# A change to a kernel

A Trainium2 kernel in Tile. Each change is traced through the code before it is run; then its result is given, and at the end why.

## The inputs

From the reference program:

~~~python
D_MODEL = 1024
BATCH = 1
SEQ = 256
DEPTH = 2
CTX_LEN = 256
GRID_W = 64
N_EVEN = (DEPTH + 1) // 2
N_ODD = DEPTH // 2
RMS_EPS = 1e-6
ADA_STD = 0.5 * D_MODEL ** -0.5
A_HEADS = 4
A_DK = 128
A_DV = 128
A_CHUNK = 64
A_WIDTH = A_HEADS * A_DV
B_GROUPS = 4
B_CH = 128
B_CHUNK = 128
B_WIDTH = B_GROUPS * B_CH
MIX_WIDTH = A_WIDTH + B_WIDTH
EVEN_IN = 3 * A_HEADS * A_DK + 2 * A_WIDTH + 2 * B_WIDTH
C_HEADS = 8
C_NOPE = 128
C_ROPE = 64
C_V = 128
C_QRANK = 384
C_KVRANK = 256
C_IN = C_QRANK + C_KVRANK + C_ROPE
Q_BLOCK = 128
ROPE_THETA = 10000.0
ATTN_SCALE = (C_NOPE + C_ROPE) ** -0.5
M_GROUPS = 4
M_PER_GROUP = 8
M_EXPERTS = M_GROUPS * M_PER_GROUP
M_TOPK = 2
M_FF = 512
M_ROWS = 256
kernel_name = 'hybrid_hgrn2_gmlp_mla_hmoe_dit'
_drawn_inputs = setup_inputs
def setup_inputs(seed: int = 0) -> dict:
    key = jax.random.key(seed)
    ks = iter(jax.random.split(key, 32))
    nrm = lambda shape, s: jax.random.normal(next(ks), shape, jnp.float32) * s
    gain = lambda shape: 1.0 + nrm(shape, 0.01)
    D = D_MODEL
    return {
        'x': nrm((BATCH, SEQ, D), 1.0),
        'c': nrm((BATCH, D), 1.0),
        'ctx': nrm((BATCH, CTX_LEN, D), 1.0),
        'c_ctx': nrm((D,), 1.0),
        'ada_w': nrm((DEPTH, D, 6 * D), ADA_STD),
        'ada_b': nrm((DEPTH, 6 * D), 0.01),
        'norm_mix_g': gain((DEPTH, D)),
        'norm_ffn_g': gain((DEPTH, D)),
        'ev_w_in': nrm((N_EVEN, D, EVEN_IN), D ** -0.5),
        'ev_lb_logits': nrm((N_EVEN + 1, A_HEADS * A_DK), 0.1),
        'ev_onorm_g': gain((N_EVEN, A_DV)),
        'ev_sgu_g': gain((N_EVEN, B_WIDTH)),
        'ev_w_s': nrm((N_EVEN, B_GROUPS, B_CHUNK, B_CHUNK), B_CHUNK ** -0.5),
        'ev_b_s': 1.0 + nrm((N_EVEN, B_GROUPS, B_CHUNK), 0.01),
        'ev_w_out': nrm((N_EVEN, MIX_WIDTH, D), MIX_WIDTH ** -0.5),
        'od_w_in': nrm((N_ODD, D, C_IN), D ** -0.5),
        'od_q_norm_g': gain((N_ODD, C_QRANK)),
        'od_w_uq': nrm((N_ODD, C_QRANK, C_HEADS * (C_NOPE + C_ROPE)), C_QRANK ** -0.5),
        'od_kv_norm_g': gain((N_ODD, C_KVRANK)),
        'od_w_ukv': nrm((N_ODD, C_KVRANK, C_HEADS * (C_NOPE + C_V)), C_KVRANK ** -0.5),
        'od_w_out': nrm((N_ODD, C_HEADS * C_V, D), (C_HEADS * C_V) ** -0.5),
        'moe_w_r1': nrm((DEPTH, D, M_GROUPS), D ** -0.5),
        'moe_b_r1': nrm((DEPTH, M_GROUPS), 0.01),
        'moe_w_r2': nrm((DEPTH, M_GROUPS, D, M_PER_GROUP), D ** -0.5),
        'moe_b_r2': nrm((DEPTH, M_GROUPS, M_PER_GROUP), 0.01),
        'moe_w_gu': nrm((DEPTH, M_EXPERTS, D, 2 * M_FF), D ** -0.5),
        'moe_w_dn': nrm((DEPTH, M_EXPERTS, M_FF, D), M_FF ** -0.5),
        'final_g': gain((D,)),
    }
def setup_inputs(seed=0):
    import zlib
    import numpy as np
    out = dict(_drawn_inputs(seed))
    spreads = {}
    factors = {'ctx': 2.858,
     'ada_b': 3.233,
     'norm_mix_g': 6.736,
     'norm_ffn_g': 5.628,
     'ev_lb_logits': 3.142,
     'ev_onorm_g': 8.0,
     'ev_sgu_g': 8.0,
     'ev_b_s': 8.0,
     'od_q_norm_g': 22.312,
     'od_kv_norm_g': 37.821,
     'moe_b_r1': 7.78,
     'moe_b_r2': 8.0,
     'final_g': 38.539}
    for name, (base, spread) in spreads.items():
        noise = np.random.default_rng([zlib.crc32(name.encode()), seed]).standard_normal(out[name].shape)
        drawn = base * np.exp(spread * noise) if base else spread * noise
        out[name] = __import__('jax').numpy.asarray(drawn.astype(out[name].dtype))
    for name, factor in factors.items():
        out[name] = (out[name] * factor).astype(out[name].dtype)
    return out
~~~

## The kernel

This version passes the check below. Parts that the changes do not touch are left out, as marked.

~~~python
from contextlib import ExitStack
import concourse.bass as bass
import concourse.tile as tile
from concourse import mybir
F32 = mybir.dt.float32
BF = mybir.dt.bfloat16
F32R = mybir.dt.float32r
I32 = mybir.dt.int32
AF = mybir.ActivationFunctionType
OP = mybir.AluOpType
AX = mybir.AxisListType
PSUM = bass.MemoryType.PSUM
DRAM = bass.MemoryType.DRAM
D = 1024
EPS = 1e-6
KC = 8
# ... lines 17 to 20 left out
def body(ctx, tc, I, out, dbg=None, stop=None):
    nc = tc.nc
    dbg = dbg or {}
    def open_wxa(l, n):
        wst = ExitStack()
        return wst, [wst.enter_context(tc.tile_pool(name=f"wxa{l}", bufs=n, side="right", reuse_waits="tile"))] * n
    consts = ctx.enter_context(tc.tile_pool(name="consts", bufs=1))
    wpa = ctx.enter_context(tc.tile_pool(name="wpa", bufs=2))
    wpb = ctx.enter_context(tc.tile_pool(name="wpb", bufs=2))
    dram = ctx.enter_context(tc.tile_pool(name="dram", bufs=1, space=DRAM))
    sm = ctx.enter_context(tc.tile_pool(name="sm", bufs=2))
    mm = nc.tensor.matmul
    tp = nc.tensor.transpose
    act = nc.scalar.activation
    V = nc.vector
# ... lines 36 to 39 left out
    xcp = ctx.enter_context(tc.tile_pool(name="xcp", bufs=1, reuse_waits="tile"))
    xx, xctx = consts.tile([128, 2, D], F32, name="xx"), xcp.tile([128, 2, D], F32, name="w")
    xs = [xx[:, 0], xx[:, 1], xctx[:, 0], xctx[:, 1]]
    for t in range(4):
        src = I["x"][0] if t < 2 else I["ctx"][0]
        nc.sync.dma_start(xs[t], src[(t % 2) * 128:(t % 2 + 1) * 128, :])
    iota = consts.tile([128, 128], F32, name="iota")
    nc.gpsimd.iota(iota, pattern=[[1, 128]], base=1, channel_multiplier=0, allow_small_or_imprecise_dtypes=True)
    ident = consts.tile([128, 128], F32, name="ident")
    nc.gpsimd.iota(ident, pattern=[[1, 128]], base=0, channel_multiplier=-1, allow_small_or_imprecise_dtypes=True)
    before = consts.tile([128, 128], BF, name="before")
    V.tensor_scalar(before, ident, 0.0, None, op0=OP.is_gt)
    V.tensor_scalar(ident, ident, 0.0, None, op0=OP.is_equal)
    ones = consts.tile([128, 128], BF, name="ones")
    V.memset(ones, 1.0)
    class Ps:
        def __init__(self, st, name, nacc, nbt, nad=0, ngu=0, ndn=0):
            self.pool = st.enter_context(tc.tile_pool(name=name, bufs=1, space=PSUM, reuse_waits="tile"))
            self.n = {"mm": nacc, "bt": nbt, "ad": nad, "gu": ngu, "dn": ndn}
        def __call__(self, tag, shape=(128, 512)):
            return self.pool.tile(list(shape), F32, name=tag, bufs=self.n[tag])
    def sigmoid_of(e, bound=True):
        if bound:
# ... lines 63 to 69 stand in the diff
        if base is None:
            V.tensor_scalar(v, ss, inv, EPS, op0=OP.mult, op1=OP.add)
        else:
# ... lines 73 to 78 stand in the diff
        V.tensor_tensor(y, y, a, op=OP.mult)
        return y
    def junk_of(n):
        return sm.tile([128, 512], BF, name="junk", bufs=1)[:, 0:n]
    def rstd_of(t, width, inv, junk=None):
        ss = sm.tile([128, 1], F32, name="ss", bufs=4)
        act(junk_of(width) if junk is None else junk, t, AF.Square, accum_out=ss)
        return rsqrt(ss, 1, inv)
    def split(src, H, L, eng=None):
        act(H, src, AF.Copy)
        (eng or V).tensor_tensor(L, src, H, op=OP.subtract)
    def mm3(out, lh, ll, rh, rl, start, stop):
        mm(out, lh, rh, start=start, stop=False, skip_group_check=True)
        mm(out, lh, rl, start=False, stop=False, skip_group_check=True)
        return mm(out, ll, rh, start=False, stop=stop, skip_group_check=True)
    def bcast_row(pool, src, n, name, eng=nc.scalar, **kw):
        t = pool.tile([128, n], F32, name=name, **kw)
        eng.dma_start(t, bass.AP(tensor=src.tensor, offset=src.offset, ap=[[0, 128], [1, n]]))
        return t
    def spread(dst, rows, Q, tag):
        for c in range(2):
            p = Q(tag, (128, 4, 128))
            for j in range(4):
                mm(p[:, j, :], ident[0:8, 4 * c + j, None].to_broadcast([8, 128]), rows, start=True, stop=True)
            act(dst[:, 512 * c:512 * c + 512], p.rearrange("p j n -> p (j n)"), AF.Copy)
    class Router:
        def __init__(self, l, NT, rs, cp, Q, eng=nc.gpsimd):
# ... lines 106 to 124 left out
            self.cm = rs.tile([128, NT, 32], F32, name="cm")
            self.wsel = rs.tile([128, NT, 32], F32, name="wsel")
            self.nb = rs.tile([128, 32], F32, name="nb")
            self.nx = rs.tile([128, 1], I32, name="nx")
            self.Mb = rs.tile([128, NT, 32], BF, name="Mb")
            self.lg = cp.tile([128, NT, 40], F32, name="lg")
            self.v0 = cp.tile([128, NT], F32, name="v0")
        def fold(self, cp):
            C, l = self.NT // 2, self.l
            col = cp.tile([128, C, 2, KC], F32, name="rcol")
            for c in range(C):
                nc.scalar.dma_start(col[:, c], mod[l, 3:5, c].rearrange("g (p k) -> p g k", k=KC))
            one = cp.tile([128, 128], F32, name="one")
            nc.gpsimd.memset(one, 1.0)
            self.wA, self.bS = [], []
            for c in range(C):
                wA = self.cp.tile([128, KC, 40], F32, name=f"wA{c}")
                s1 = cp.tile([128, 40], F32, name="s1")
                bS = self.cp.tile([128, 40], F32, name=f"bS{c}")
                V.tensor_tensor(wA, self.wr, col[:, c, 0, :, None].to_broadcast([128, KC, 40]), op=OP.mult)
                V.tensor_reduce(s1, wA.rearrange("p k e -> p e k"), axis=AX.X, op=OP.add)
                p = self.Q("bt")
                mm(p[:, 0:40], one, s1, start=True, stop=True)
                V.tensor_tensor(bS, p[:, 0:40], self.br, op=OP.add)
                V.tensor_tensor(wA, self.wr, col[:, c, 1, :, None].to_broadcast([128, KC, 40]), op=OP.mult)
                self.wA.append(wA)
                self.bS.append(bS)
        def half(self, t):
            ss = sm.tile([128, 1], F32, name="ss", bufs=4)
# ... lines 154 to 163 stand in the diff
                p = Q("bt", (128, 4, 128))
# ... lines 165 to 175 stand in the diff
                act(hs[:, 0, :], xs[t], AF.Identity, scale=rstd)
                V.scalar_tensor_tensor(hs[:, 1, :], xs[t], rstd, hs[:, 0, :], op0=OP.mult, op1=OP.subtract)
# ... lines 178 to 188 stand in the diff
                return cp.tile([128, NT] + shape, dt, name=f"{name}{t0}")
            def first_hot(x, m, name):
                q = small([5, 8], name)
                e = [128, 5 * NT, 8]
                x, m, qf = x.rearrange("p t g e -> p (t g) e"), m.rearrange("p t g -> p (t g)"), q.rearrange("p t g e -> p (t g) e")
                V.tensor_tensor(qf, x, m[:, :, None].to_broadcast(e), op=OP.is_equal)
                V.scalar_tensor_tensor(qf, qf, -16.0, self.io8[:, None, :].to_broadcast(e), op0=OP.mult, op1=OP.add)
                mn = small([5], name + "m").rearrange("p t g -> p (t g)")
                V.tensor_reduce(mn, qf, axis=AX.X, op=OP.min)
                V.tensor_tensor(qf, qf, mn[:, :, None].to_broadcast(e), op=OP.is_equal)
                return q
            fl = lambda x: x.rearrange("p t g e -> p (t g e)")
            x = lg.rearrange("p t (g e) -> p t g e", g=5)
            m1, m2, l3, hb = small([5], "m1"), small([5], "m2"), small([5, 8], "l3"), small([5, 8], "hb")
            V.tensor_reduce(m1, x, axis=AX.X, op=OP.max)
            h1 = first_hot(x, m1, "h1")
            V.scalar_tensor_tensor(fl(l3), fl(h1), -3.0e38, fl(x), op0=OP.mult, op1=OP.add)
            V.tensor_reduce(m2, l3, axis=AX.X, op=OP.max)
            h2 = first_hot(l3, m2, "h2")
            V.tensor_tensor(fl(hb), fl(h1), fl(h2), op=OP.add)
            Mb = self.Mb
            def chosen(dst, h):
                for i in range(NT):
# ... lines 212 to 246 stand in the diff
                mm(pc[:, 0:32], ones, self.Mb[:, u, :], start=u == 0, stop=u == self.NT - 1)
            nbm = cp.tile([128, 256], F32, name="hh", bufs=2).rearrange("p (e i) -> p e i", i=8)
            V.tensor_copy(nbm, pc[:, 0:32, None].to_broadcast([128, 32, 8]))
            V.tensor_tensor(nbm, nbm, self.thr[:, None, :].to_broadcast([128, 32, 8]), op=OP.is_gt)
            V.tensor_reduce(self.nb, nbm, axis=AX.X, op=OP.add)
            nxf = cp.tile([128, 1], F32, name="nxf")
            V.tensor_reduce(nxf, self.nb, axis=AX.X, op=OP.add)
            V.tensor_copy(self.nx, nxf)
    mark = {}
    def load(src, pool, eng=nc.sync):
        r = []
        for i in range(src.shape[0] // 512):
            w = pool.tile([128, 4, src.shape[1]], F32, name="w")
            mark["load"] = eng.dma_start(w, src[i * 512:(i + 1) * 512, :].rearrange("(k p) n -> p k n", p=128))
            r.append(w)
        return r
    mod = dram.tile([2, 6, 2, D], F32, name="mod")
    def even_layer(HL, main):
        pst = ExitStack()
        P = Ps(pst, "ps0", 4, 3, 1)
        W_in, W_out = I["ev_w_in"][0], I["ev_w_out"][0]
        rs = main.enter_context(tc.tile_pool(name="rs0", bufs=1, reuse_waits="tile"))
        ast = ExitStack()
        ap = ast.enter_context(tc.tile_pool(name="ada", bufs=1))
        with ExitStack() as st:
            ep = st.enter_context(tc.tile_pool(name="early", bufs=1))
            mp = st.enter_context(tc.tile_pool(name="mix0", bufs=1))
# ... lines 274 to 278 left out
            cst = ap.tile([128, KC, 32], F32, name="cst")
# ... lines 280 to 290 left out
            nc.gpsimd.iota(sbi, pattern=[[1, 24], [0, 2]], base=0, channel_multiplier=-1,
# ... lines 292 to 298 left out
            nc.gpsimd.iota(jp, pattern=[[1, 128]], base=0, channel_multiplier=-1, allow_small_or_imprecise_dtypes=True)
# ... lines 300 to 306 left out
            V.memset(gain, 0.0)
            gains = {(1, 1): 0, (0, 4): 1, (1, 4): 2}
            for (l, g), i in gains.items():
                src = I["norm_mix_g" if g == 1 else "norm_ffn_g"][l]
                for j in range(4):
                    nc.gpsimd.dma_start(gain[32 * j:32 * j + 2, i], bass.AP(tensor=src.tensor, offset=src.offset + j * 128,
                                                                            ap=[[0, 2], [512, 2], [1, 128]]))
            def ada_load(l, c, pool):
                return load(I["ada_w"][l][:, c * 512:(c + 1) * 512], pool, nc.gpsimd if l and c >= 12 else nc.sync)
# ... lines 316 to 333 stand in the diff
                    act(r, pa[:, 0:128], AF.Copy)
                for j in range(4):
                    nc.gpsimd.dma_start(mod[l, g, :, half * 512 + j * 128:half * 512 + (j + 1) * 128],
                                        r[32 * j:32 * j + 2, :])
            hH = [HL.tile([128, KC, 256], F32R, name=f"hH{c}") for c in range(2)]
            hL = [HL.tile([128, KC, 256], F32R, name=f"hL{c}") for c in range(2)]
            first, w0 = {}, []
            for hf in range(2):
                for g in range(2):
                    first[2 * g + hf] = ada_load(0, 2 * g + hf, wpb if (hf, g) == (1, 0) else rp)
                w0 += load(W_in[hf * 512:(hf + 1) * 512, 2048:2560], wpa)
            ahead = [w0]
# ... lines 346 to 348 left out
            dg0 = rp.tile([128, D], BF, name="sq", bufs=1)
            for t in range(4):
                V.tensor_scalar(dg[:, t, :], ident, rstd_of(xs[t], D, 1.0 / D, dg0), None, op0=OP.mult)
            for k in range(KC):
# ... lines 353 to 356 left out
                if k % 2:
                    act(raw[k], p, AF.Copy)
# ... lines 359 to 361 left out
            cols = [ep.tile([128, 2, 4, 2], F32, name=f"cols{hf}") for hf in range(2)]
            def first_cols(hf):
# ... lines 364 to 367 left out
                V.scalar_tensor_tensor(cols[hf][:, 1], cols[hf][:, 1], 1.0,
                                       gmix[:, 4 * hf:4 * hf + 4, None].to_broadcast([128, 4, 2]), op0=OP.add, op1=OP.mult)
            def modulated(k):
                if k % 4 == 0:
                    first_cols(k // 4)
                co = cols[k // 4][:, :, k % 4]
                for c in range(2):
# ... lines 375 to 377 left out
                    split(raw[k][:, cs_], hH[c][:, k, :], hL[c][:, k, :])
            def tok(a, k, t):
                return a[t // 2][:, k, (t % 2) * 128:(t % 2 + 1) * 128]
# ... lines 381 to 385 left out
                        nc.sync.dma_start(w[:, :, part, :],
                                          W_in[i * 512:(i + 1) * 512, part * 512 + h * 128:part * 512 + (h + 1) * 128]
                                          .rearrange("(k p) n -> p k n", p=128))
                    r.append(w)
                return r
            todo = [(0, c) for c in range(4, 12)] + [(1, c) for c in range(12)]
            adaq = []
            def ada_ahead(pool=wpb):
                if todo:
# ... lines 395 to 401 stand in the diff
                    ada_next()
                if k == 4 and nxt is not None:
                    ahead.append(nxt())
            def proj(aH, aL, nxt, pre=None):
                w = ahead.pop(0)
                acc = [P("mm") for _ in range(4)]
                for k in range(KC):
                    if pre is not None:
                        pre(k)
                    WH = mp.tile([128, 512], F32R, name="WH", bufs=4)
                    WL = mp.tile([128, 512], F32R, name="WL", bufs=4)
                    split(w[k // 4][:, k % 4, :], WH, WL)
                    for t in range(4):
                        mm3(acc[t], tok(aH, k, t), tok(aL, k, t), WH, WL, k == 0, k == KC - 1)
                    between(k, nxt, pre is not None)
                return acc
            def evac(t, dst, p):
                act(dst, p, AF.Copy) if t % 2 else V.tensor_copy(dst, p)
            ada_ahead()
            acc = proj(hH, hL, lambda: load_head(0, wpa), modulated)
            rst.close()
            gst = ExitStack()
            gp = gst.enter_context(tc.tile_pool(name="gla", bufs=1, side="right", reuse_waits="tile"))
            lb = gp.tile([128, 512], F32, name="lb")
            olb = gp.tile([128, 512], F32, name="olb")
            with tc.issue_after(mark["load"].ins):
# ... lines 428 to 435 left out
                R = Router(0, 4, rs, ap, P, nc.sync)
# ... lines 437 to 465 left out
            H = {}
            def head_proj(h, nxt):
                w = ahead.pop(0)
                acc = [P("mm") for _ in range(4)]
                for k in range(KC):
                    WH = mp.tile([128, 512], F32R, name="WH", bufs=4)
                    WL = mp.tile([128, 512], F32R, name="WL", bufs=4)
# ... lines 473 to 490 left out
            def gla(h):
                qT, f, v = H.pop(h)
                hs = slice(h * 128, (h + 1) * 128)
# ... lines 494 to 502 left out
                qd, kd, kt, S, dec = {}, {}, {}, {}, {}
# ... lines 504 to 540 left out
                for d in range(2):
                    S[d] = gp.tile([128, 7, 128], F32, name=f"S{d}")
# ... lines 543 to 564 left out
                ss = sm.tile([128, 8], F32, name="ssh", bufs=2)
                V.tensor_reduce(ss[:, 0:4], o2, axis=AX.X, op=OP.add)
                rstd = rsqrt(ss[:, 0:4], 4, 1.0 / 128)
# ... lines 568 to 574 left out
                a = vp.tile([128, 512], F32, name="ge", bufs=2)
# ... lines 576 to 581 left out
            cH, cL = [], []
# ... lines 583 to 602 left out
            acc = proj(hH, hL, lambda: load(W_in[:, 2560:3072], wpa))
# ... lines 604 to 606 left out
            for t in range(4):
# ... lines 608 to 613 left out
                rstd = rsqrt(mv[:, 1:2], 1, 1.0)
# ... lines 615 to 621 left out
            acc = proj(hH, hL, lambda: load(W_out[:, 0:512], wpa))
# ... lines 623 to 626 left out
            cH += [HL.tile([128, KC, 256], F32R, name=f"hH{c}") for c in range(2)]
            cL += [HL.tile([128, KC, 256], F32R, name=f"hL{c}") for c in range(2)]
# ... lines 629 to 637 left out
            acc0 = [P("mm") for _ in range(4)]
            for k in range(KC):
                cat_split(k)
                WH = mp.tile([128, 512], F32R, name="WH", bufs=4)
                WL = mp.tile([128, 512], F32R, name="WL", bufs=4)
                split(w[k // 4][:, k % 4, :], WH, WL)
                for t in range(4):
                    mm3(acc0[t], tok(cH, k, t), tok(cL, k, t), WH, WL, k == 0, k == KC - 1)
                if k in (1, 4) and adaq:
                    ada_next()
        with ExitStack() as st:
            cp = st.enter_context(tc.tile_pool(name="out0", bufs=1, reuse_waits="tile"))
            R.cp = R.hp = cp
            R.hn = "h2T"
            def residual(t, half, p):
                hs = slice(half * 512, (half + 1) * 512)
                if t % 2 == 0:
                    g_ = mod[0, 2, t // 2]
                    gates[half] = cp.tile([128, 512], F32, name="gate", bufs=2)
                    nc.scalar.dma_start(gates[half], bass.AP(tensor=g_.tensor, offset=g_.offset + half * 512,
                                                            ap=[[0, 128], [1, 512]]))
                y = cp.tile([128, 512], F32, name="ymix", bufs=2)
                V.tensor_tensor(y, p, gates[half], op=OP.mult)
                (V if half else nc.gpsimd).tensor_tensor(xs[t][:, hs], xs[t][:, hs], y, op=OP.add)
            gates = {}
            R.fold(cp)
# ... lines 664 to 688 stand in the diff
        pst.close()
        return wst, wxa, R
    def moe(R, wxa, nwb, out=None):
        l, NT, cm, wsel, nb, nx, hs = R.l, R.NT, R.cm, R.wsel, R.nb, R.nx, R.hs
        with ExitStack() as st:
            mo = st.enter_context(tc.tile_pool(name=f"moe{l}", bufs=1, reuse_waits="tile"))
            Q = Ps(st, f"psm{l}", 0, 1, 3, 2, 2)
            gate = [bcast_row(mo, mod[l, 5, c], D, f"gt{c}", eng=nc.gpsimd) for c in range(NT // 2)]
            if out is not None:
                fgr = mo.tile([8, 128], F32, name="fgr")
                nc.gpsimd.dma_start(fgr, I["final_g"].rearrange("(k p) -> k p", p=128))
            wxb = st.enter_context(tc.tile_pool(name=f"wxb{l}", bufs=nwb, reuse_waits="tile"))
            n_load = 6 * NE
            if l == 0:
                turn = [wpb] * 2 + [wpa] * 2 + wxa + [wxb] * nwb
                turn = [turn[(i - n_load) % len(turn)] for i in range(len(turn))]
            else:
                turn = [wpb] * 2 + [wpa] * 2 + wxa + [xcp] + [wxb] * nwb
            loads = []
            def load_to(n):
                for i in range(len(loads), min(n, n_load)):
                    p, j = divmod(i, 12)
                    e, j, src = (2 * p + j // 4, j % 4, I["moe_w_gu"]) if j < 8 else (2 * p + (j - 8) // 2, j % 2, I["moe_w_dn"])
                    w = turn[i % len(turn)].tile([128, 2, D], F32, name="w")
# ... lines 713 to 723 left out
            def onehots(places, io, name="P", bufs=1):
                a, n = places.shape[2], io.shape[1]
                P = mo.tile([128, NT, a * n], F32R, name=name, bufs=bufs)
# ... lines 727 to 738 left out
            def gather(P, xT, q0=0, q1=4):
                n = P.shape[2]
                m = 512 // n
                for cb in range(2 * q0 // m, 2 * q1 // m):
                    px = Q("ad", (128, m, n))
                    for j in range(m):
                        k = cb * m + j
                        for i in range(2 * NT):
                            t, part = divmod(i, 2)
                            mm(px[:, j, :], hs[t][:, part, 256 * (k // 2) + k % 2:256 * (k // 2) + 256:2], P[:, t, :],
                               start=i == 0, stop=i == 2 * NT - 1)
                    if R.mod is None:
                        if cb % 2:
                            act(xT[:, cb * m:cb * m + m], px, AF.Copy)
                        else:
                            V.tensor_copy(xT[:, cb * m:cb * m + m], px)
                        continue
                    for j in range(m):
                        k = cb * m + j
                        S, A = [R.mod[:, g, k:k + 1] for g in range(2)]
                        if j % 2:
                            act(xT[:, k], px[:, j], AF.Identity, scale=A, bias=S)
                        else:
                            V.tensor_scalar(xT[:, k], px[:, j], A, S, op0=OP.mult, op1=OP.add)
# ... lines 763 to 817 left out
            def finish(hT, w, PT, ws, fg, z):
                py = [Q("dn") for _ in range(2)]
                o_ = mo.tile([128, 2, D], F32, name="xT", bufs=1)
                o = [o_[:, t] for t in range(2)]
                v0 = mo.tile([128, 2], F32, name="v0")
# ... lines 823 to 834 left out
                for c in range(2):
# ... lines 836 to 842 left out
                    for t in range(2):
                        ss = sm.tile([128, 1], F32, name="ss", bufs=4)
# ... lines 845 to 849 left out
                        rstd = rsqrt(ss, 1, 1.0 / D, v0[:, t:t + 1])
# ... lines 851 to 897 left out
            def overflow(n):
                def small(shape, name, dt=F32):
                    return mo.tile([128] + shape, dt, name=name)
# ... lines 901 to 911 left out
                with tc.For_i(0, n, 1):
# ... lines 913 to 939 left out
                    P = onehots(cme, iota, "y0", 2)
                    xT = mo.tile([128, 8, 128], F32, name="y1", bufs=2)
# ... lines 942 to 950 left out
            def one_hots(g):
                return onehots(cm[:, :, 4 * g:4 * g + 4], iota[:, 0:CAP])
            def rows_tile():
                return mo.tile([128, 8, 256], F32, name="xT", bufs=1)
            def step(p):
                nonlocal xT, P
# ... lines 957 to 961 left out
                Pw = weigh(P, odd, wsel[:, :, 2 * p:2 * p + 2])
                if more:
                    P = one_hots((p + 1) // 2)
                end = p == last and out is not None
                h = [gate_up(xT, b, lambda j: w[j])]
                if end:
                    z = [[None] * 2 for _ in range(2)]
                    for c, t in ((0, 0), (0, 1), (1, 0)):
                        z[t][c] = Q("ad")
                        total(z[t][c], t, c, pend)
                    PT, ws = back(Pw)
                h.append(gate_up(xT, b + CAP, lambda j: w[4 + j]))
                n = 2 * NT
                if more:
                    xT = rows_tile()
                    gather(P, xT, 0, 3)
# ... lines 978 to 985 stand in the diff
                if end:
                    finish(hT, w[8:], PT, ws, fg, z)
                    return
                if more:
                    gather(P, xT, 3, 4)
                else:
                    combine(pend, n - 1, n)
                    pend.clear()
                PT, ws = back(Pw)
                if p < last:
                    gated = p == last - 1 and out is not None
# ... lines 997 to 1006 stand in the diff
                combine(pend)
                pend.clear()
            i = len(loads)
            while turn[i % len(turn)] is not wpa:
                i += 1
            load_to(i)
            n = nc.values_load(nx[0:1, 0:1], min_val=0, max_val=15)
            with tc.If(n > 0):
                overflow(n)
            with tc.manual_schedule(engines=pes):
                for p in range(MID[l] + 1, NP):
                    if p == last and out is not None:
                        fg = mo.tile([128, D], F32, name="y1", bufs=2)
                        spread(fg, fgr, Q, "bt")
                    step(p)
    def odd_layer(HL, main):
        rs = main.enter_context(tc.tile_pool(name="rs1", bufs=1, reuse_waits="tile"))
        with ExitStack() as st:
            lp = st.enter_context(tc.tile_pool(name="mla", bufs=1, reuse_waits="tile"))
            Q = Ps(st, "psa", 4, 4)
            R = Router(1, 2, rs, lp, Q)
            W_in = I["od_w_in"][0]
            wa, wb = load(W_in[:, 0:384], wpa), load(W_in[:, 384:704], wpb)
            cs = lp.tile([128, 2, 2, 128], F32, name="cs")
            nc.gpsimd.dma_start(cs, I["rope"].rearrange("(t p) a n -> p t a n", p=128))
            rows = lp.tile([37, 128], F32, name="mrow")
# ... lines 1033 to 1039 left out
            cols = lp.tile([128, 2, 2, KC], F32, name="mcol")
            V.tensor_copy(cols.rearrange("p g c k -> p (g c k)"), pm[:, 0:32])
            R.mod = rs.tile([128, 2, KC], F32, name="rmod")
# ... lines 1043 to 1050 left out
            def rope(dsts, src, t, nh):
                n = 64 * nh
                fl, halves = lambda x: x.rearrange("p h n -> p (h n)"), lambda x: x.rearrange("p (q b n) -> p q b n", b=2, n=16)
# ... lines 1054 to 1059 left out
            with tc.tile_pool(name="inp", bufs=2, reuse_waits="tile") as ip:
                def normT(p, width, t, dst, g0, low=None):
                    n = width // 128
                    q = ip.tile([128, 384], F32, name="nrm")[:, 0:width]
                    rstd = rstd_of(p, width, 1.0 / width)
# ... lines 1065 to 1123 left out
            with tc.tile_pool(name="att", bufs=1, reuse_waits="tile") as at:
# ... lines 1125 to 1135 left out
                for g in range(4):
# ... lines 1137 to 1164 left out
                    for h in range(2):
# ... lines 1166 to 1179 left out
                        for t in range(2):
# ... lines 1181 to 1188 left out
                            P = at.tile([128, 4, 128], F32, name="P", bufs=2)
# ... lines 1190 to 1203 left out
            with tc.tile_pool(name="rt1", bufs=1, reuse_waits="tile") as R.cp, \
                    tc.tile_pool(name="out1", bufs=1, reuse_waits="tile") as cp:
# ... lines 1206 to 1208 left out
                ws = [load(I["od_w_out"][0][:, half * 512:(half + 1) * 512], (wpa, wpb)[half]) for half in range(2)]
                def residual(t, half, p):
                    hs = slice(half * 512, (half + 1) * 512)
                    y = cp.tile([128, 512], F32, name="ymix", bufs=1)
                    V.tensor_tensor(y, p, gate[:, hs], op=OP.mult)
                    V.tensor_tensor(xs[t][:, hs], xs[t][:, hs], y, op=OP.add)
                acc = [Q("mm") for _ in range(2)]
                for k in range(KC):
                    kn = kp.tile([128, 2, 512], F32R, name="kn")
                    WH, WL = kn[:, 0], kn[:, 1]
                    split(ws[0][k // 4][:, k % 4, :], WH, WL)
                    for t in range(2):
                        tq = slice(t * 128, (t + 1) * 128)
                        mm3(acc[t], oH[:, k, tq], oL[:, k, tq], WH, WL, k == 0, k == KC - 1)
                for t in range(2):
                    residual(t, 0, acc[t])
                    R.half(t)
                WH, WL, rstds = [], [], []
                for t in range(2):
                    tq = slice(t * 128, (t + 1) * 128)
                    acc = Q("mm")
                    for k in range(KC):
                        if t == 0:
                            WH.append(cp.tile([128, 512], F32R, name=f"WH{k}"))
                            WL.append(cp.tile([128, 512], F32R, name=f"WL{k}"))
                            split(ws[1][k // 4][:, k % 4, :], WH[k], WL[k], nc.gpsimd if k % 2 else None)
# ... lines 1235 to 1243 stand in the diff
        wst, wxa, R = even_layer(HL, main)
        if stop != "even":
            moe(R, wxa, 4)
        wst.close()
    if stop:
        return
    wst, wxa = open_wxa(1, 8)
    with ExitStack() as main:
        HL = main.enter_context(tc.tile_pool(name="hl1", bufs=1, side="right", reuse_waits="tile"))
        R = odd_layer(HL, main)
        moe(R, wxa, 4, out)
# ... lines 1255 to 1259 left out
def rope_table():
    import numpy as np
    half, grid_w, seq = 32, 64, 256
    inv = np.float32(10000.0) ** (-np.arange(0, half, 2, dtype=np.float32) / np.float32(half))
    r = np.repeat(np.arange(seq // grid_w, dtype=np.float32), grid_w)
    col = np.tile(np.arange(grid_w, dtype=np.float32), seq // grid_w)
    ang = np.stack([r[:, None] * inv, col[:, None] * inv], axis=1).astype(np.float32)
    cos, sin = np.cos(ang), np.sin(ang)
    one = np.stack([np.stack([cos, cos], axis=2), np.stack([-sin, sin], axis=2)], axis=1).reshape(seq, 2, 64)
    return np.ascontiguousarray(np.concatenate([one, one], axis=2).astype(np.float32))
def kernel(**inputs):
# ... lines 1271 to 1275 left out
    for name in _INS + ["rope"]:
        a = rope_table() if name == "rope" else np.ascontiguousarray(inputs[name])
        arrays[f"in_{name}_dram"] = a
        I[name] = nc.dram_tensor(f"in_{name}_dram", a.shape, mybir.dt.from_np(a.dtype), kind="ExternalInput").ap()
# ... lines 1280 to 1285 left out
~~~

## The check

Each version is built for the chip and then run in the instruction-level simulator with its race detector on. The run must end, and the outputs must be finite and agree with the reference within bounds. A version can fail by a data race, a semaphore race, a deadlock, NaN or inf, wrong values, a read of memory that it has not written, or a refusal by the build. The simulator fills memory that was never written with NaN and refuses most reads of bytes that still belong to an earlier tile. Tile gives a tile its slot at its first write; tiles of one tag take their slots in the order in which the code first writes them, while other ready work may be reordered; a deadlock over slots is found when the kernel is built.

## Change 1, to the kernel above

~~~diff
--- before.py
+++ after.py
@@ -63,7 +63,7 @@
             V.tensor_scalar(e, e, 1.0e19, None, op0=OP.min)
         act(e, e, AF.Ln, bias=1.0)
         act(e, e, AF.Exp, scale=-1.0)
-    def rsqrt(ss, n, inv, base=None):
+    def rsqrt(ss, n, inv, base=None, mid=None):
         v = sm.tile([128, 8], F32, name="rs_v", bufs=4)[:, :n]
         y = sm.tile([128, 8], F32, name="rs_y", bufs=6)[:, :n]
         a = sm.tile([128, 8], F32, name="rs_a", bufs=4)[:, :n]
@@ -73,6 +73,8 @@
             V.scalar_tensor_tensor(v, ss, inv, base, op0=OP.mult, op1=OP.add)
         act(y, v, AF.Ln)
         act(y, y, AF.Exp, scale=-0.5)
+        if mid is not None:
+            mid()
         V.tensor_tensor(a, y, y, op=OP.mult)
         V.tensor_tensor(a, a, v, op=OP.mult)
         V.tensor_scalar(a, a, -0.5, 1.5, op0=OP.mult, op1=OP.add)
@@ -154,10 +156,16 @@
             act(junk_of(512), xs[t][:, 0:512], AF.Square, accum_out=ss)
             V.tensor_scalar(self.v0[:, t:t + 1], ss, 1.0 / D, EPS, op0=OP.mult, op1=OP.add)
         def tile(self, t):
-            cp, Q, c = self.cp, self.Q, t // 2
+            ss = self.square(t)
+            rstd = rsqrt(ss, 1, 1.0 / D, self.v0[:, t:t + 1])
+            self.logits(t, rstd, self.turn(t))
+            return rstd
+        def square(self, t):
             ss = sm.tile([128, 1], F32, name="ss", bufs=4)
             act(junk_of(512), xs[t][:, 512:1024], AF.Square, accum_out=ss)
-            rstd = rsqrt(ss, 1, 1.0 / D, self.v0[:, t:t + 1])
+            return ss
+        def turn(self, t):
+            Q = self.Q
             xT = self.hp.tile([128, KC, 128], F32, name=self.hn, bufs=2)
             xv = xs[t].rearrange("t (p k) -> t k p", k=KC)
             for kk in range(2):
@@ -165,11 +173,12 @@
                 for k in range(4):
                     tp(p[:, k, :], xv[:, kk * 4 + k, :], ident)
                 act(xT[:, kk * 4:kk * 4 + 4, :], p, AF.Copy)
-            pl = Q("bt")
+            return xT
+        def logits(self, t, rstd, xT):
+            c, pl = t // 2, self.Q("bt")
             for k in range(KC):
                 mm(pl[:, 0:40], xT[:, k, :], self.wA[c][:, k, :], start=k == 0, stop=k == KC - 1)
             V.scalar_tensor_tensor(self.lg[:, t, :], pl[:, 0:40], rstd, self.bS[c], op0=OP.mult, op1=OP.add)
-            return rstd
         def rows(self, t, rstd, hs, A=None, S=None):
             self.hs[t] = hs
             if A is None:
@@ -178,11 +187,24 @@
                 return
             h2 = self.cp.tile([128, D], F32, name="h2", bufs=2)
             V.scalar_tensor_tensor(h2, xs[t], rstd, A, op0=OP.mult, op1=OP.mult)
-            nc.gpsimd.tensor_tensor(h2, h2, S, op=OP.add)
+            yield
+            V.tensor_tensor(h2, h2, S, op=OP.add)
             if t == 0:
                 dump(f"h2_{self.l}", h2)
-            split(h2, hs[:, 0, :], hs[:, 1, :])
-        def route(self, t0, t1):
+            yield
+            act(hs[:, 0, :], h2, AF.Copy)
+            yield
+            V.tensor_tensor(hs[:, 1, :], h2, hs[:, 0, :], op=OP.subtract)
+        def place(self, t0, t1):
+            Mb = self.Mb
+            prk = self.Q("bt", (128, 4, 32))
+            for t in range(t0, t1):
+                i = t - t0
+                mm(prk[:, i, :], before, Mb[:, t, :], start=i == 0, stop=t == 0, skip_group_check=True)
+                for u in range(t):
+                    mm(prk[:, i, :], ones, Mb[:, u, :], start=False, stop=u == t - 1, skip_group_check=True)
+            V.scalar_tensor_tensor(self.cm[:, t0:t1], prk[:, 0:t1 - t0, :], 1.0, Mb[:, t0:t1], op0=OP.add, op1=OP.mult)
+        def choose(self, t0, t1):
             NT, cp, Q, lg, l = t1 - t0, self.cp, self.Q, self.lg[:, t0:t1], self.l
             ts = slice(t0, t1)
             def small(shape, name, dt=F32):
@@ -212,35 +234,29 @@
                     V.tensor_tensor(dst[:, i].rearrange("p (g e) -> p g e", g=4), h[:, i, 1:5, :],
                                     h1[:, i, 0, 0:4, None].to_broadcast([128, 4, 8]), op=OP.mult)
             chosen(Mb[:, ts], hb)
-            prk = Q("bt", (128, 4, 32))
-            for i in range(NT):
-                t = t0 + i
-                mm(prk[:, i, :], before, Mb[:, t, :], start=i == 0, stop=t == 0, skip_group_check=True)
-                for u in range(t):
-                    mm(prk[:, i, :], ones, Mb[:, u, :], start=False, stop=u == t - 1, skip_group_check=True)
-            cm = self.cm[:, ts]
-            V.scalar_tensor_tensor(cm, prk[:, 0:NT, :], 1.0, Mb[:, ts], op0=OP.add, op1=OP.mult)
-            ge = small([4], "gex")
-            V.tensor_tensor(ge, lg[:, :, 0:4], m1[:, :, 0:1].to_broadcast([128, NT, 4]), op=OP.subtract)
-            act(ge, ge, AF.Exp)
-            gs, gmax = small([1], "gs"), small([1], "gmax")
-            V.tensor_reduce(gs[:, :, 0], ge, axis=AX.X, op=OP.add)
-            V.tensor_reduce(gmax[:, :, 0], ge, axis=AX.X, op=OP.max)
-            V.reciprocal(gs, gs)
-            V.tensor_tensor(gs, gs, gmax, op=OP.mult)
-            w1, w2, hw = small([5], "w1"), small([5], "w2"), small([5, 8], "l3")
-            V.tensor_tensor(w2, m2, m1, op=OP.subtract)
-            act(w2, w2, AF.Exp)
-            V.tensor_scalar(w1, w2, 1.0, None, op0=OP.add)
-            V.reciprocal(w1, w1)
-            V.tensor_tensor(w1, w1, gs.to_broadcast([128, NT, 5]), op=OP.mult)
-            V.tensor_tensor(w2, w1, w2, op=OP.mult)
-            for h, w in ((hb, w1), (h2, w2)):
-                src = h1 if h is hb else h2
-                V.tensor_tensor(h.rearrange("p t g e -> p (t g) e"), src.rearrange("p t g e -> p (t g) e"),
-                                w.rearrange("p t g -> p (t g)")[:, :, None].to_broadcast([128, NT * 5, 8]), op=OP.mult)
-            V.tensor_tensor(fl(hw), fl(hb), fl(h2), op=OP.add)
-            chosen(self.wsel[:, ts], hw)
+            def rest():
+                ge = small([4], "gex")
+                V.tensor_tensor(ge, lg[:, :, 0:4], m1[:, :, 0:1].to_broadcast([128, NT, 4]), op=OP.subtract)
+                act(ge, ge, AF.Exp)
+                gs, gmax = small([1], "gs"), small([1], "gmax")
+                V.tensor_reduce(gs[:, :, 0], ge, axis=AX.X, op=OP.add)
+                V.tensor_reduce(gmax[:, :, 0], ge, axis=AX.X, op=OP.max)
+                V.reciprocal(gs, gs)
+                V.tensor_tensor(gs, gs, gmax, op=OP.mult)
+                w1, w2, hw = small([5], "w1"), small([5], "w2"), small([5, 8], "l3")
+                V.tensor_tensor(w2, m2, m1, op=OP.subtract)
+                act(w2, w2, AF.Exp)
+                V.tensor_scalar(w1, w2, 1.0, None, op0=OP.add)
+                V.reciprocal(w1, w1)
+                V.tensor_tensor(w1, w1, gs.to_broadcast([128, NT, 5]), op=OP.mult)
+                V.tensor_tensor(w2, w1, w2, op=OP.mult)
+                for h, w in ((hb, w1), (h2, w2)):
+                    src = h1 if h is hb else h2
+                    V.tensor_tensor(h.rearrange("p t g e -> p (t g) e"), src.rearrange("p t g e -> p (t g) e"),
+                                    w.rearrange("p t g -> p (t g)")[:, :, None].to_broadcast([128, NT * 5, 8]), op=OP.mult)
+                V.tensor_tensor(fl(hw), fl(hb), fl(h2), op=OP.add)
+                chosen(self.wsel[:, ts], hw)
+            return rest
         def blocks(self, cp, Q):
             pc = Q("bt")
             for u in range(self.NT):
@@ -316,18 +332,27 @@
             def ada_chunk(l, c, w, cols=None):
                 g, half = divmod(c, 2)
                 pa = P("ad")
+                if cols is None:
+                    return ada_sums(l, c, w, pa)
                 for k in range(KC):
                     for j in range(4):
                         mm(pa[32 * j:32 * j + 32, 0:128], cst[:, k, :], w[k // 4][:, k % 4, j * 128:(j + 1) * 128],
-                           start=k == 0, stop=cols is not None and k == KC - 1, skip_group_check=True)
+                           start=k == 0, stop=k == KC - 1, skip_group_check=True)
                 r = ap.tile([128, 128], F32, name="ada_r", bufs=2)
-                if cols is not None:
-                    act(r, pa[:, 0:128], AF.Copy)
-                    tp(cols[:, c, :], r, ident)
-                    return
+                act(r, pa[:, 0:128], AF.Copy)
+                tp(cols[:, c, :], r, ident)
+            def ada_sums(l, c, w, pa):
+                for k in range(KC):
+                    for j in range(4):
+                        mm(pa[32 * j:32 * j + 32, 0:128], cst[:, k, :], w[k // 4][:, k % 4, j * 128:(j + 1) * 128],
+                           start=k == 0, stop=False, skip_group_check=True)
                 for j in range(4):
                     mm(pa[32 * j:32 * j + 2, 0:128], sbi[:, l * 12 + c, :], adab[:, j * 128:(j + 1) * 128],
                        start=False, stop=True, skip_group_check=True)
+                return l, c, pa
+            def ada_out(l, c, pa):
+                g, half = divmod(c, 2)
+                r = ap.tile([128, 128], F32, name="ada_r", bufs=2)
                 if (l, g) in gains:
                     V.scalar_tensor_tensor(r, pa[:, 0:128], 1.0, gain[:, gains[l, g], half], op0=OP.add, op1=OP.mult)
                 else:
@@ -395,7 +420,7 @@
                     l, c = todo.pop(0)
                     adaq.append((l, c, ada_load(l, c, pool)))
             def ada_next():
-                ada_chunk(*adaq.pop(0))
+                ada_out(*ada_chunk(*adaq.pop(0)))
                 ada_ahead()
             def between(k, nxt, first=False):
                 if k in ((4, 6) if first else (1, 4)) and adaq:
@@ -664,25 +689,75 @@
             ada_ahead(wpa)
             for t in range(4):
                 residual(t, 0, acc0[t])
-            rows, w, WH, WL = {}, ahead[0], [], []
-            for t in range(4):
-                c = t // 2
-                if t % 2 == 0:
-                    rows[c] = (bcast_row(cp, mod[0, 4, c], D, "rA"), bcast_row(cp, mod[0, 3, c], D, "rS"))
-                acc = P("mm")
-                for k in range(KC):
+            w, WH, WL, acc = ahead[0], [], [], {}
+            rA, rS = {}, {}
+            def mod_rows(c):
+                rA[c], rS[c] = (bcast_row(cp, mod[0, i, c], D, n, eng=nc.gpsimd) for i, n in ((4, "rA"), (3, "rS")))
+            def project(t, k0, k1):
+                if k0 == 0:
+                    acc[t] = P("mm")
+                for k in range(k0, k1):
                     if t == 0:
                         WH.append(cp.tile([128, 512], F32R, name=f"WH{k}"))
                         WL.append(cp.tile([128, 512], F32R, name=f"WL{k}"))
                         split(w[k // 4][:, k % 4, :], WH[k], WL[k])
-                    mm3(acc, tok(cH, k, t), tok(cL, k, t), WH[k], WL[k], k == 0, k == KC - 1)
-                R.half(t)
-                residual(t, 1, acc)
-                rstd = R.tile(t)
-                if t == 3:
-                    R.route(0, 3)
-                    R.route(3, 4)
-                R.rows(t, rstd, HL.tile([128, 2, D], F32R, name=("hH0", "hL0", "hH1", "hL1")[t]), *rows[c])
+                    mm3(acc[t], tok(cH, k, t), tok(cL, k, t), WH[k], WL[k], k == 0, k == KC - 1)
+            def rows_of(t):
+                return R.rows(t, rstd[t], HL.tile([128, 2, D], F32R, name=("hH0", "hL0", "hH1", "hL1")[t]), rA[t // 2], rS[t // 2])
+            mod_rows(0)
+            rstd, rows, xT = {}, {}, {}
+            with tc.manual_schedule(engines={mybir.EngineType.PE, mybir.EngineType.DVE, mybir.EngineType.Activation}):
+                project(0, 0, 4)
+                sums = ada_chunk(*adaq.pop(0))
+                project(0, 4, KC)
+                R.half(0)
+                ada_out(*sums)
+                ada_ahead()
+                for t in range(4):
+                    if t < 3:
+                        R.half(t + 1)
+                        if t < 2:
+                            project(t + 1, 0, 4)
+                    residual(t, 1, acc[t])
+                    if t:
+                        rows[t - 1] = rows_of(t - 1)
+                        next(rows[t - 1])
+                    ss = R.square(t)
+                    rstd[t] = rsqrt(ss, 1, 1.0 / D, R.v0[:, t:t + 1], (lambda: next(rows[t - 1])) if t else None)
+                    if t == 3:
+                        R.logits(2, rstd[2], xT[2])
+                    xT[t] = R.turn(t)
+                    if t:
+                        next(rows[t - 1])
+                        next(rows[t - 1], None)
+                    if t == 2:
+                        mod_rows(1)
+                    if t < 2:
+                        project(t + 1, 4, KC)
+                        R.logits(t, rstd[t], xT[t])
+                        if t == 1:
+                            sums = ada_chunk(*adaq.pop(0))
+                            ada_ahead(wpa)
+                            project(3, 0, 4)
+                            ada_out(*sums)
+                    elif t == 2:
+                        project(3, 4, KC)
+                rows[3] = rows_of(3)
+                next(rows[3])
+                sums = ada_chunk(*adaq.pop(0)) if adaq else None
+                R.logits(3, rstd[3], xT[3])
+                next(rows[3])
+                if sums:
+                    ada_out(*sums)
+                    sums = ada_chunk(*adaq.pop(0)) if adaq else None
+                rest = R.choose(0, 4)
+                next(rows[3])
+                next(rows[3], None)
+                R.place(0, 4)
+                if sums:
+                    ada_out(*sums)
+            assert not adaq and not todo
+            rest()
             while adaq:
                 ada_next()
         ast.close()
@@ -978,8 +1053,6 @@
                 elif end:
                     z[1][1] = Q("gu")
                     total(z[1][1], 1, 1, pend)
-                elif p == 0:
-                    gather(P[:, :, 128:256], xT[:, :, 128:256])
                 else:
                     combine(pend, 0, n - 1)
                 hT = turned(h)
@@ -997,10 +1070,11 @@
                     pend.append((down(hT, lambda j: (w[8 + j], w[10 + j]), ws, gated), PT))
                 else:
                     settle(hT, w[8:], PT, ws)
-            P = one_hots(0)
+            with tc.high_priority():
+                P = one_hots(0)
             with tc.manual_schedule(engines=pes):
                 xT = rows_tile()
-                gather(P[:, :, 0:128], xT[:, :, 0:128])
+                gather(P, xT)
                 R.blocks(mo, Q)
                 for p in range(MID[l] + 1):
                     step(p)
@@ -1235,9 +1309,12 @@
                         mm3(acc, oH[:, k, tq], oL[:, k, tq], WH[k], WL[k], k == 0, k == KC - 1)
                     residual(t, 1, acc)
                     rstds.append(R.tile(t))
-                R.route(0, 2)
+                rest = R.choose(0, 2)
+                R.place(0, 2)
+                rest()
                 for t in range(2):
-                    R.rows(t, rstds[t], HL.tile([128, 2, D], F32R, name=f"s{t}"))
+                    for _ in R.rows(t, rstds[t], HL.tile([128, 2, D], F32R, name=f"s{t}")):
+                        pass
         return R
     with ExitStack() as main:
         HL = main.enter_context(tc.tile_pool(name="hl", bufs=1))
~~~

### Trace

1. Hunks in order.
   - `rsqrt` gains a callback `mid` after its two ACT calls.
   - `Router.tile` is split into `square`, `turn` and `logits` (tags `ss`, `h2T`, PSUM `bt`).
   - `rows` becomes a generator, and its add moves from GpSimd to VectorE.
   - `route` becomes `choose`, `place` and the returned `rest`.
   - `ada_chunk` splits off `ada_sums` and `ada_out` (PSUM `ad`, tag `ada_r`).
   - `ada_next` chains the two.
   - The out0 loop is rewritten under `manual_schedule` over PE, DVE and Activation, with `mod_rows` on the GpSimd queue.
   - moe: one whole first gather, no `p == 0` branch, `one_hots(0)` under high priority.
   - The odd layer adopts the new calls.

2. Is `rows` stepped the right number of times? There are three `yield`s, so four advances are needed. For t=1, rows[0] gets `next(rows[t - 1])` (the h2 multiply), the `mid` lambda (add S), then after `turn` the ACT copy into `hs[:, 0, :]`, and `next(rows[t - 1], None)` for the subtract. At t=2 and t=3 the same happens for rows[1] and rows[2]. rows[3] gets two plain advances around `R.logits(3, ...)`, one after `choose`, and a last with default None. All four finish. In the odd layer `A is None` returns with no yield, and `for _ in` still runs that body and sets `self.hs[t]`.

3. Is each `acc[t]` complete before `residual(t, 1, acc[t])`?
   - acc[0]: k 0–3, then 4–7, before the loop.
   - acc[1]: k 0–3 early in t=0, k 4–7 at that trip's end.
   - acc[2]: both halves in t=1.
   - acc[3]: k 0–3 at the end of t=1, k 4–7 at t=2.
   Each is created at k0 == 0, with `start` at k == 0 only. Tag `mm` has four slots, and `acc0` gives all four up in the `residual(t, 0, ...)` loop above. `WH` and `WL` are appended while t=0, k 0–7, before any other t uses them.

4. Does `hs` overwrite operands still to be read? `rows_of(0)` takes tag `hH0`, whose one slot holds cH[0], read by projections 0 and 1. Its first write is the ACT copy after `R.turn(1)` in trip 1, and `project(1, 4, KC)` stands in trip 0. `hL0` (rows 1) is written in trip 2, later still. `hH1` (rows 2) is written in trip 3, after `project(3, 4, KC)` of trip 2. `hL1` is after the loop. Every reader precedes the writer in code order, so the fixed engine orders cannot make a cycle here.

5. Can `rA`/`rS`, one slot each, lock? `mod_rows(1)` is called at t == 2 after all four advances of rows[1]. The last readers of the first pair, rows[1]'s multiply by A and add of S, come earlier in that trip. The new pair is first read by rows[2] in trip 3. The DRAM rows mod[0,3] and mod[0,4] come from chunks (0,6) to (0,9), near the head of `todo`. `R.fold(cp)` already reads them before this block, so their writers are emitted.

6. Other rotating tags.
   - `h2T` has two slots: xT[0] is consumed in trip 0, xT[1] in trip 1, and xT[2] in trip 3 ahead of `R.turn(3)`, which takes xT[1]'s slot.
   - `rs_y` has six slots, and at most four rstds are alive.
   - `rs_v` and `rs_a` have four and die within the call.
   - `h2` has two, each finished one trip later.
   - `bt` has three, each evacuated within the helper that wrote it.
   - `gate` has two: residual(0,1) reuses half 0's first tile, already read; residual(2,1) the second, also read.
   - v0 column t is written by `R.half(t)` before the `rsqrt` that reads it: half(0) before the loop, half(t+1) in trip t.

7. PSUM `ad` has one bank. Each `ada_chunk` is followed by its `ada_out` before the next chunk: the first pair around `project(0, 4, KC)`, the second around `project(3, 0, 4)`, the last two in the tail. `ada_sums` keeps `start=k == 0` on all four quadrants and the closing bias matmul, so has_written behaves as before. The PSUM page of the Trainium skill confines a first_mm clear to the bank and quadrants written; the accumulators in other banks keep their bits while a chunk runs between k 3 and k 4. The `cols` path still closes its group and transposes.

8. Does `assert not adaq and not todo` hold, and does `pop(0)` ever meet an empty queue? `todo` has 8 + 12 = 20 chunks. The printed calls are two in the first `proj`, two in each of two later ones, and two in the `acc0` loop, 8 in all. `head_proj`'s calls are left out; two per head over four heads would make 16. That leaves four: `adaq` two deep after `ada_ahead(wpa)`, refilled once after the first out and once at t == 1, two for the tail. The new block consumes exactly four. The left-out part keeps this from being fully closed, though the numbers meet.

9. Weight slots: chunk 17 sits in wpb, 18 in wpa. `ada_ahead()` refills wpb after the PE reads of chunk 17, and `ada_ahead(wpa)` refills wpa after those of 18. Both loads are on the sync queue and need only PE work already emitted. `ahead[0]`'s pool is left out; its readers all finish in `project(0, ...)`, ahead of the t == 1 chunk, so the order holds for wpa too.

10. `choose(0, 4)` and `place(0, 4)`: `small` now has NT 4 under one suffix in place of 3 + 1, about the same bytes. `prk` has four rows, i = 0..3. Only i == 0 starts; the other columns find clear bits and overwrite, then the `ones` matmuls add, u < t. Mb is written by `chosen` in `choose` before `place`. `rest` rewrites hb only after Mb has taken it, and fills `wsel` before `ast.close()` ends `lg`. The reused `l3` tag's earlier tile was last read in `first_hot`.

11. The add now on VectorE: h2 and rS start at partition 0, fp32 SBUF, so the VectorE page's quadrant hang condition (two SBUF inputs starting in different quadrants) is not met. Its output dtype is unchanged.

12. moe: `gather(P, xT)` has n = 256, m = 2, cb 0..3, k 0..7, px two by 256 fp32 = 2 KiB, one bank. It covers all of xT, the 128:256 columns included, so removing the p == 0 gather leaves no hole. At p == 0 the `else` now calls `combine(pend, 0, n - 1)` with pend empty. `combine` is left out, but the old p == 0 trip already reached `combine(pend, n - 1, n)` with the same empty list, since `more` had to be false there. P's input cm is complete from `place`; priority does not remove that dependency.

13. Names: `mybir.EngineType` members and `tc.high_priority` are builder calls with no printed definition; the Trainium skill does not say.

14. Weighing: no fault was found. The riskiest new access is the `hs` write over the cH slots under a fixed engine order, closed by `project(1, 4, KC)` in trip 0 and `project(3, 4, KC)` in trip 2. The residue is a deadlock from an unseen slot holder or a failed count in the assert. The forecast is a pass.

Verdict before the run: it passes the check (chance of passing: 85 in 100).

### Result

The version passed the check. It also gave the right result on a Trainium2 chip.

## Why change 1 passed

A near version produced NaN or inf:

~~~text
NonfiniteError: mod_88 has 65536 nan elements, 50%
~~~

From that version to this one:

~~~diff
--- before.py
+++ after.py
@@ -717,5 +717,6 @@
                     if t < 3:
                         R.half(t + 1)
-                        project(t + 1, 0, 4)
+                        if t < 2:
+                            project(t + 1, 0, 4)
                     residual(t, 1, acc[t])
                     if t:
@@ -735,4 +736,9 @@
                         project(t + 1, 4, KC)
                         R.logits(t, rstd[t], xT[t])
+                        if t == 1:
+                            sums = ada_chunk(*adaq.pop(0))
+                            ada_ahead(wpa)
+                            project(3, 0, 4)
+                            ada_out(*sums)
                     elif t == 2:
                         project(3, 4, KC)
@@ -751,5 +757,5 @@
                 if sums:
                     ada_out(*sums)
-            print("left", len(adaq), len(todo))
+            assert not adaq and not todo
             rest()
             while adaq:
~~~

The easiest place to break was the count of conditioning chunks. `todo` holds 8 + 12 = 20. The printed `ada_next` sites account for 8; two per head over four heads, a count inferred from left-out lines, would bring it to 16. That leaves four for the new block: two in `adaq` after `ada_ahead(wpa)`, two in `todo`. The old closing loop drained both, because each `ada_next` ends in `ada_ahead()`. The new tail calls `ada_chunk` and `ada_out` bare, so nothing refills there and `while adaq:` finds an empty list.

The near version lacked the t == 1 lines. It took one chunk and refilled, took two in the tail, and left the last, (1, 11), in `todo`. `divmod(11, 2)` gives g = 5, half = 1, so mod[1, 5] columns 512 to 1023 were never written. `bcast_row(mo, mod[l, 5, c], D, ...)` in the l = 1 `moe` reads a 128 × 1024 view; half of it is 128 × 512 = 65536, the message's count and 50%. The message names only `mod_88`, so this reader is likely, not stated.

Here `ada_ahead(wpa)` at t == 1 queues that chunk, the tail finishes it, and `assert not adaq and not todo` guards the count while building. The rule, that every chunk in `todo` must reach `ada_out`, comes from the code.

The trace in hindsight. The forecast was right. Step 8 decided it: 20 chunks, 16 taken earlier, four for the block. Step 8 rested on the left-out `head_proj` lines for eight of its sixteen calls. The two runs together settle what was left for the block: the assert held, so at most four chunks, and the near version, which handles three, left one unwritten. Step 9 rested on `ahead[0]`'s unprinted pool and step 13 on the builder's names; the build and run settle both for this version. Step 14 ranked the `hs` slot reuse as riskiest; the near run shows the chunk count was the easier thing to break.

To carry over. When a loop that drains a work queue is replaced by hand-placed consumers, count items, takes and refills, and check that a consumer which no longer refills cannot leave the last item, and so its output rows, unwritten.
